# A change to a kernel

A Trainium2 kernel in raw Bass. Each change is traced through the code before it is run; then its result is given, and at the end why.

## The inputs

From the reference program:

~~~python
D_MODEL = 1024
BATCH = 1
SEQ = 256
DEPTH = 4
N_MIXERS = 3
PLE_DIM = 256
D_FF = 2816
EPS = 1e-6
HG_HEADS = 8
HG_DK = D_MODEL // HG_HEADS
HG_DV = D_MODEL // HG_HEADS
HG_CHUNK = 64
ML_HEADS = 4
ML_DQK = D_MODEL // 2 // ML_HEADS
ML_DV = D_MODEL // ML_HEADS
ML_CHUNK = 64
ML_GATE_CAP = 15.0
SW_HEADS = 16
SW_KV_HEADS = 4
SW_GROUP = SW_HEADS // SW_KV_HEADS
SW_HD = 64
WINDOW = 128
SW_BLOCK = 128
N_A = (DEPTH + 2) // 3
N_B = (DEPTH + 1) // 3
N_C = DEPTH // 3
DEPTH_2 = 1
HEAD_DIM = 64
BRANCH_WIDTH = D_MODEL // 2
A_GROUPS = ((128, 1), (512, 4), (2048, 16))
A_HEADS = BRANCH_WIDTH // HEAD_DIM
B_HEADS = BRANCH_WIDTH // HEAD_DIM
B_KV_HEADS = B_HEADS // 4
M_HEADS = 4
M_HEAD_DIM = BRANCH_WIDTH // M_HEADS
N_MEM = 256
GRID_W = 64
ROPE_THETA = 10000.0
Q_BLOCK = 128
NORM_EPS = 1e-6
NEG_INF = -1e30
N_BRANCHES = 3
A_QKV = 3 * len(A_GROUPS) * A_HEADS * HEAD_DIM
B_Q = B_HEADS * HEAD_DIM
B_KV = B_KV_HEADS * HEAD_DIM
M_Q = M_HEADS * M_HEAD_DIM
def setup_inputs(seed=0):
    out = dict(first_inputs(seed))
    for name, value in second_inputs(seed + 1).items():
        if name != "x":
            out[name + "_2"] = value
    return out
def setup_inputs(seed=0):
    import zlib
    import numpy as np
    out = dict(_drawn_inputs(seed))
    spreads = {}
    factors = {'hg_g_norm': 3.362,
     'ml_norm': 6.156,
     'sw_q_norm': 8.0,
     'sw_k_norm': 8.0,
     'sw_sinks': 117.573,
     'b_merge_2': 3.172,
     'q_norm_2': 3.883,
     'k_norm_2': 14.668,
     'g_mem_2': 9.524,
     'w_br_a_2': 3.67,
     'g_post_2': 5.481}
    for name, (base, spread) in spreads.items():
        noise = np.random.default_rng([zlib.crc32(name.encode()), seed]).standard_normal(out[name].shape)
        drawn = base * np.exp(spread * noise) if base else spread * noise
        out[name] = __import__('jax').numpy.asarray(drawn.astype(out[name].dtype))
    for name, factor in factors.items():
        out[name] = (out[name] * factor).astype(out[name].dtype)
    return out
~~~

## The kernel

This version passes the check below. Parts that the changes do not touch are left out, as marked.

~~~python
from contextlib import ExitStack
import numpy as np
import concourse.bass as bass
from concourse import mybir
F32 = mybir.dt.float32
F32R = mybir.dt.float32r
U8 = mybir.dt.uint8
ALU = mybir.AluOpType
ACT = mybir.ActivationFunctionType
AX_X = mybir.AxisListType.X
P = 128
T = 256
TB = T // P
D_MODEL = 1024
# ... lines 15 to 36 left out
UNIT = 2048
RAW = 4
SPLIT = 3
BANKS = 4
# ... lines 41 to 44 left out
KINDS = {
    "ffn": dict(units=HCH + STEPS, banks=HCH, norms=1, resid=KC, hidden=HCH, acc=1),
    "ple": dict(units=5, banks=4, norms=1, resid=KC, ple=1),
    "hg": dict(units=20, banks=20, norms=1, resid=KC, hg=1, wide=2),
    "ml": dict(units=16, banks=16, norms=1, resid=KC, ml=1, wide=2),
    "sw": dict(units=10, banks=10, norms=1, resid=KC, sw=1),
    "second": dict(units=55, banks=49, norms=1, resid=KC, second=1, wide=5),
# ... lines 52 to 282 left out
def build(nc, phases, x_t, p_t, mem_t, weights, smalls_d, post_rows, c_common, c_levels, c_swa, c_second, out):
    begin = starts(phases)
    NU = begin[-1]["units"]
    with ExitStack() as ctx:
# ... lines 287 to 302 left out
        rcol = sb("rcol", [P, 4])
# ... lines 304 to 309 left out
        S = sb("scratch", [P, 18176])
# ... lines 311 to 318 left out
        def chunks(at, n, t=T):
# ... lines 320 to 327 left out
        weights_used = sem("weights_used")
        bank_read = sem("bank_read")
        wide_block = sem("wide_block")
# ... lines 331 to 365 left out
        def at(i, what):
            return begin[i].get(what, 0)
# ... lines 368 to 372 left out
        def bank(e, ring=BANKS):
            return ps[:, e % ring, :]
        def pair_of(e, ring=BANKS):
            return bank(e, ring).rearrange("p (c t) -> p c t", c=2)
# ... lines 377 to 399 left out
        def norm_bank(i):
            return bank(at(i, "banks") + 3) if phases[i][0] == "ple" else ps[:, 7, :]
# ... lines 402 to 411 left out
        FFN_T = [chunks(UNIT + T + 2 * T * i, 2) for i in range(2)]
# ... lines 413 to 417 left out
        HG_V = S[:, 3 * UNIT:4 * UNIT].rearrange("p (b f) -> p b f", b=TB)
# ... lines 419 to 436 left out
        ATT_SW = (ATT_2[0] + [S[:, 0:1024]], ATT_2[1])
# ... lines 438 to 478 left out
        def quad_groups(Q, K, V, pairs, window):
            out = []
            for quad in range(pairs):
                for n in range(TB):
                    k0 = P if window and n == 0 else 0
                    g = dict(slots=4, width=256, k0=k0, scale=HD ** -0.5, scores=[], values=[], quad=quad, n=n)
                    for hh in range(4):
# ... lines 486 to 489 left out
                        g["scores"].append((slot * 256 + k0, T - k0, Q[r, c, n * P:(n + 1) * P], K[r, quad // 2, keys]))
# ... lines 491 to 494 left out
        def memory_groups():
            out = []
            for n in range(TB):
                g = dict(slots=4, width=256, k0=0, scale=P ** -0.5, scores=[], values=[], n=n)
                for h in range(M_HEADS):
                    g["scores"].append((h * 256, 256, SE_QM[:, h, n * P:(n + 1) * P], SE_KM[:, h, :]))
# ... lines 501 to 504 left out
        def dilated_groups(half):
            out = []
            QA, KA, VA = SE_A[half]
            for hp in range(2):
                for n in range(TB):
                    g = dict(slots=2, width=512, k0=0, scale=HD ** -0.5, scores=[], values=[], masked=True, hp=hp, n=n)
                    own_block = slice(n * P, (n + 1) * P)
                    for a, col, keys in ((0, 0, slice(0, T)), (1, 256, own_block), (2, 384, own_block)):
                        for h in range(2):
                            r, c = head_half(h), 2 * a + hp
                            g["scores"].append((512 * h + col, keys.stop - keys.start, QA[r, c, own_block], KA[r, c, keys]))
# ... lines 516 to 530 left out
        ATT = "scores bias exp probs turned pt out taken"
        own = []
        for i, (kind, _) in enumerate(phases):
            names = {"hg": "lbdiff lbexp sig forget qsilu qk blank diag level masked copied o sq sums logs rs gate prod",
                     "ml": "wif gates lin soft row cols ucol bcast arg exp scores w num den guard gexp nrm h sq sums rs done gate prod",
                     "sw": "sq sums rs qk",
                     "second": "xfinal memhi memready memsq memsum memsums memrs memcols sq sums rs x rot swapped roped gate gated mhi mlo merge merged high low post fsq fin frs turned vturn rows"
# ... lines 538 to 571 left out
        def _(pool):
# ... lines 573 to 587 left out
            for i, (kind, layer) in enumerate(phases):
# ... lines 589 to 591 left out
                elif kind == "hg":
                    pool.wait_ge(weights_used, at(i, "units") + 1)
# ... lines 594 to 605 left out
        def _(pe):
# ... lines 607 to 611 left out
            def project(n, e, a, operand_ready=None, by=1, ring=BANKS, besides={}, order=range(KC)):
                pe.wait_ge(weights_split, n + 1)
                pe.wait_ge(bank_read, e + 1 + BANKS - ring)
                for place, k in enumerate(order):
                    if place in besides:
                        besides[place]()
                    if operand_ready:
                        pe.wait_ge(operand_ready[0], operand_ready[1] + place // by + 1)
                    for half in range(2):
                        wc = slice(k * 256 + half * P, k * 256 + (half + 1) * P)
                        for j, (l, r) in enumerate(passes(n % SPLIT, a, k, wc, slice(0, T), True)):
                            last = nc.tensor.matmul(bank(e, ring)[:, half * T:(half + 1) * T], l, r,
                                                    start=(place == 0 and j == 0 and half == 0),
                                                    stop=(place == KC - 1 and j == 2), skip_group_check=True)
                last.then_inc(weights_used, 1)
            def project_tokens(n, e, a, ring=BANKS, besides={}):
                pe.wait_ge(weights_split, n + 1)
                pe.wait_ge(bank_read, e + 1 + BANKS - ring)
                for b in range(TB):
                    for k in range(KC):
                        if k % 2 == 0 and 4 * b + k // 2 in besides:
                            besides[4 * b + k // 2]()
                        wc = slice(k * 256, (k + 1) * 256)
                        for j, (l, r) in enumerate(passes(n % SPLIT, a, k, wc, slice(b * P, (b + 1) * P), False)):
                            last = nc.tensor.matmul(bank(e, ring)[:, b * T:(b + 1) * T], l, r,
                                                    start=(k == 0 and j == 0), stop=(k == KC - 1 and j == 2))
                last.then_inc(weights_used, 1)
            def project_wide(n, e, a, part, ring=BANKS, besides={}, operand_ready=None):
                pe.wait_ge(weights_split, n + 1)
                for b in range(TB):
                    if part == 0:
                        pe.wait_ge(bank_read, e + b + 1 + BANKS - ring)
                    for place in range(4):
                        k = 4 * part + place
                        if 4 * b + place in besides:
                            besides[4 * b + place]()
# ... lines 648 to 650 left out
                        for j, (l, r) in enumerate(passes(n % SPLIT, a, k, wc, slice(b * P, (b + 1) * P), False)):
                            last = nc.tensor.matmul(bank(e + b, ring), l, r, start=(k == 0 and j == 0),
                                                    stop=(k == KC - 1 and j == 2))
                    if part == 1 and b == 0:
                        last.then_inc(wide_block, 1)
                last.then_inc(weights_used, 1)
            def rows(n, a, slot, first, last_unit, cleared=None, finished=None):
# ... lines 658 to 669 left out
                last.then_inc(weights_used, 1)
# ... lines 671 to 691 left out
            def ffn(i):
                n0, e0, h0 = at(i, "units"), at(i, "banks"), at(i, "hidden")
                x0 = KC * i
                def up(j, operand_ready=None, parts=False):
# ... lines 696 to 710 left out
                    last.then_inc(weights_used, 1)
                def up_in_rows(j):
# ... lines 713 to 726 left out
                    last.then_inc(weights_used, 1)
# ... lines 728 to 740 left out
                def first_down():
# ... lines 742 to 749 left out
                    last.then_inc(weights_used, 1)
                def down(d):
# ... lines 752 to 764 left out
                    last.then_inc(weights_used, 1)
# ... lines 766 to 777 left out
            def ple(i):
# ... lines 779 to 782 left out
                project(n0 + 1, e0, XG, (xg_ready, x0), besides={6: lambda: norm_sums(i)}, order=arrival(i))
                project(n0 + 2, e0 + 1, XG)
                project(n0 + 3, e0 + 2, XG)
                pe.wait_ge(rstd_ready, i + 1)
                if phases[i + 1:i + 2] == [("second", 0)]:
                    pe.wait_ge(own[i + 1]["memrs"], 1)
                    project(n0 + 4, e0 + 3, XG)
# ... lines 790 to 793 left out
                for half in range(2):
                    if half:
                        pe.wait_ge(bank_read, e0 + 2 + 5)
                    for k in range(KC):
                        wc = slice(k * 256 + half * P, k * 256 + (half + 1) * P)
                        for j, (l, r) in enumerate(passes(n % SPLIT, XG, k, wc, slice(0, T), True)):
                            last = nc.tensor.matmul(bank(e0 + 3 - half)[:, half * T:(half + 1) * T], l, r,
                                                    start=(k == 0 and j == 0), stop=(k == KC - 1 and j == 2),
                                                    skip_group_check=True)
                    last.then_inc(weights_used if half else ple_half, 1)
            def mixer_head(i):
                n0, e0 = at(i, "units"), at(i, "banks")
                project(n0, e0, XG, (xg_ready, KC * i), order=arrival(i))
                project(n0 + 1, e0 + 1, XG)
                norm_sums(i)
                project(n0 + 2, e0 + 2, XG)
                token_columns(i)
                project(n0 + 3, e0 + 3, XG)
            def w_out(i, n, e):
                for u in range(4):
                    project(n + u, e + u, MO, (mo_ready, 4 * rcols(i)) if u == 0 else None, by=2)
            def w_out_by_halves(i, n, e):
                ready = 4 * rcols(i)
                for part in range(2):
                    for u in range(2):
# ... lines 819 to 821 left out
                        for k in range(4 * part, 4 * part + 4):
                            if u == 0:
                                pe.wait_ge(mo_ready, ready + k // 2 + 1)
                            for half in range(2):
                                wc = slice(k * 256 + half * P, k * 256 + (half + 1) * P)
                                for j, (l, r) in enumerate(passes((n + u) % SPLIT, MO, k, wc, slice(0, T), True)):
                                    last = nc.tensor.matmul(bank(e + u)[:, half * T:(half + 1) * T], l, r,
                                                            start=(k == 0 and j == 0 and half == 0),
                                                            stop=(k == KC - 1 and j == 2), skip_group_check=True)
                        if part == 1:
                            last.then_inc(weights_used, 1)
                for u in range(2, 4):
                    project(n + u, e + u, MO)
            def hg(i):
# ... lines 836 to 838 left out
                for u in range(4, 8):
                    project(n0 + u, e0 + u, XG)
                def diagonal():
                    pe.wait_ge(bank_read, e0 + 8 + 4)
                    pe.wait_ge(m["forget"], 4)
# ... lines 844 to 880 left out
                def outputs():
# ... lines 882 to 884 left out
                    for h in range(HG_HEADS):
                        o = ps[:, 4 + h // 2, (h % 2) * T:(h % 2 + 1) * T]
                        v = HG_V[:, :, h * P:(h + 1) * P]
# ... lines 888 to 903 left out
                project_wide(n0 + 8, e0 + 8, XG, 0, ring=2)
                diagonal()
                level(0)
                project_wide(n0 + 9, e0 + 8, XG, 1, ring=2)
                level(1)
                project_wide(n0 + 10, e0 + 10, XG, 0, ring=2, besides={5: lambda: level(2)})
                project_wide(n0 + 11, e0 + 10, XG, 1, ring=2, besides={2: lambda: level(3)})
                level(4)
                project(n0 + 12, e0 + 12, XG, ring=2, besides={5: lambda: level(5)})
                project(n0 + 13, e0 + 13, XG, ring=2, besides={2: lambda: level(6), 6: across})
                project(n0 + 14, e0 + 14, XG, ring=2,
                        besides={2: outputs, 3: lambda: both_sums(0), 6: lambda: both_sums(2)})
                project(n0 + 15, e0 + 15, XG, ring=2)
                pe.wait_ge(m["logs"], 4)
                w_out_by_halves(i, n0 + 16, e0 + 16)
            def ml(i):
# ... lines 920 to 939 left out
                for h in range(ML_HEADS):
                    nc.tensor.matmul(ps[:, h, 0:T], ML_K[:, h, 0:P], ML_Q[:, h, :], start=True, stop=True)
                    nc.tensor.matmul(ps[:, h, T:T + P], ML_K[:, h, P:T], ML_Q[:, h, P:T],
                                     start=True, stop=True).then_inc(m["scores"], 1)
# ... lines 944 to 972 left out
                for u in range(8, 12):
                    project(n0 + u, e0 + u, XG)
                w_out(i, n0 + 12, e0 + 12)
            def group_steps(g0, groups):
                def scores(g):
                    if g >= len(groups):
                        return
                    pe.wait_ge(att["exp"], g0 + g)
                    if "ready" in groups[g]:
                        pe.wait_ge(*groups[g]["ready"])
                    for col, n, q, k in groups[g]["scores"]:
                        last = nc.tensor.matmul(ps[:, 3 + col // 512, col % 512:col % 512 + n], q, k, start=True, stop=True)
                    last.then_inc(att["scores"], 1)
# ... lines 986 to 1007 left out
                return scores, turn, values
            def attention(g0, groups, bufs):
                PR, PT = bufs
                def scores(g):
                    if g >= len(groups):
                        return
                    G = groups[g]
                    first_bank = 2 * ((g + 1) % 2) if g else 6
                    if g >= 2:
                        pe.wait_ge(att["exp"], g0 + g - 1)
                    for s in range(G["slots"]):
                        head = grouped_head(2 * G["quad"] + s % 2, s // 2)
                        o = ps[:, first_bank + s // 2, s % 2 * 256 + G["k0"]:(s % 2 + 1) * 256]
                        for j, (slope, distance) in enumerate(sw_bias(head, G["k0"])):
                            nc.tensor.matmul(o, slope, distance, start=(s % 2 == 0 and j == 0), stop=False,
                                             skip_group_check=True)
                    if "ready" in G:
                        pe.wait_ge(*G["ready"])
                    for at_, n, q, k in G["scores"]:
                        o = ps[:, first_bank + at_ // 512, at_ % 512:at_ % 512 + n]
                        last = nc.tensor.matmul(o, q, k, start=False, stop=True, skip_group_check=True)
                    last.then_inc(att["scores"], 1)
# ... lines 1030 to 1049 left out
                return scores, turn, values
            def sw(i):
# ... lines 1052 to 1061 left out
                project(n0 + 4, e0 + 4, XG)
# ... lines 1063 to 1065 left out
                scores, turn, values = attention(att_before(i), groups, ATT_SW)
                def first_scores():
                    pe.wait_ge(m["rs"], 4)
                    pe.wait_ge(phase_consts, 16)
                    scores(0)
                    sums(4)
                pe.wait_ge(bank_read, e0 + 4 + 4)
                project_tokens(n0 + 5, e0 + 5, XG, besides={5: first_scores, 6: lambda: scores(1)})
                pe.wait_ge(bank_read, e0 + 6 + 4)
                for g in range(7):
                    scores(g + 2)
# ... lines 1077 to 1080 left out
                def w_out_part(u, chunks_):
# ... lines 1082 to 1085 left out
                    for k in chunks_:
                        if u == 0:
                            pe.wait_ge(mo_ready, 4 * rcols(i) + k // 2 + 1)
                        for half in range(2):
                            wc = slice(k * 256 + half * P, k * 256 + (half + 1) * P)
                            for j, (l, r) in enumerate(passes(n % SPLIT, MO, k, wc, slice(0, T), True)):
                                last = nc.tensor.matmul(bank(e)[:, half * T:(half + 1) * T], l, r,
                                                        start=(k == 0 and j == 0 and half == 0),
                                                        stop=(k == KC - 1 and j == 2), skip_group_check=True)
                    if chunks_[-1] == KC - 1:
                        last.then_inc(weights_used, 1)
# ... lines 1097 to 1104 left out
                for u in range(2, 4):
                    project(n0 + 6 + u, e0 + 8 + u, MO)
# ... lines 1107 to 1109 left out
            def second(i):
                m = own[i]
                n0, e0 = at(i, "units"), at(i, "banks")
                project(n0, e0, MO, (m["memready"], 0))
                project(n0 + 1, e0 + 1, MO)
                norm_sums(i)
                pe.wait_ge(m["memrs"], 1)
                for b in range(TB):
                    last = nc.tensor.matmul(ps[:, 4, T + b:T + b + 1], SE_RMEM[0:1, b * P:(b + 1) * P], ones[0:1, 0:1],
                                            start=True, stop=True)
                last.then_inc(m["memcols"], 1)
                project_wide(n0 + 2, e0 + 2, MO, 0)
                token_columns(i)
                project_wide(n0 + 3, e0 + 2, MO, 1)
                project(n0 + 4, e0 + 4, XG, (xg_ready, KC * i))
                project(n0 + 5, e0 + 5, XG)
                project(n0 + 6, e0 + 6, XG)
                def flat(v):
                    return v.rearrange("p c t -> p (c t)")
                def b_sums():
                    for p in range(3):
                        pe.wait_ge(m["sq"], p + 1)
                        n = SE_B[p].shape[1]
                        nc.tensor.matmul(ps[:, 5 + p, 0:n * T], halves, flat(SE_SQ[:, 2 * p:2 * p + n]),
                                         start=True, stop=True).then_inc(m["sums"], 1)
                    for b in range(TB):
                        last = nc.tensor.transpose(ps[:, 4, b * P:(b + 1) * P], SE_KVB[:, 1, b * P:(b + 1) * P], ident)
                    last.then_inc(m["vturn"], 1)
                def b_rotations():
                    for p in range(3):
# ... lines 1140 to 1146 stand in the diff
                for G in first[2:]:
                    G["ready"] = (m["roped"], 3)
                for half in range(2):
                    u0 = 9 + 9 * half
                    groups = dilated_groups(0) if half else first
                    scores, turn, values = group_steps(att_before(i, 2 * half), groups)
                    if not half:
                        scores(0)
                    first_scores = group_steps(att_before(i, 2 + half), dilated_groups(half))[0]
                    for u in range(9):
                        n, e = n0 + u0 + u, e0 + u0 + u
                        if u < 6:
                            project(n, e, XG, ring=2, besides={2: b_rotations} if u + half == 0 else {})
                        elif u < 8:
                            project_wide(n, e - u % 2, XG, u % 2, ring=2)
                        else:
                            project_tokens(n, e, XG, ring=2)
                        if u == 7:
# ... lines 1165 to 1178 stand in the diff
                    for u in range(4):
                        if br == 0 and u == 1:
                            pe.wait_ge(bank_read, e0 + 33 + 4)
                        project(n + u, e + u, XG)
                    if br == 0:
                        banks_clear(att_before(i, 4))
                    pe.wait_ge(m["mlo"], br + 1)
                    rows(n + 4, MO, 4 * (br % 2), True, False, cleared=(m["merged"], 4 * br - 3, 1) if br else None)
                    rows(n + 5, MO, 4 * (br % 2) + 2, False, True, finished=m["rows"])
                    n, e = n + 6, e + 4
                def turn_x(u):
                    pe.wait_ge(m["merged"], 9 + u)
                    for c in (2 * u, 2 * u + 1):
                        for r in range(RES):
                            cols = slice(r // 2 * T + c % 2 * P, r // 2 * T + (c % 2 + 1) * P)
                            last = nc.tensor.matmul(ps[head_half(r), 4 + u, cols], token_order(x[:, c])[:, r], ident,
                                                    start=True, stop=True)
                    last.then_inc(m["turned"], 1)
                project_wide(n, e, XG, 0, operand_ready=m["low"], besides={1: lambda: turn_x(0), 2: lambda: turn_x(1)})
                project_wide(n + 1, e, XG, 1, operand_ready=m["low"])
                project_wide(n + 2, e + 2, XG, 0)
                project_wide(n + 3, e + 2, XG, 1)
                turn_x(2)
                turn_x(3)
            pe.wait_ge(idle_operand, 1)
            for _ in range(IDLE_STEPS):
# ... lines 1205 to 1209 left out
        def _(act):
            def high(m):
                if m >= NU:
                    return
                act.wait_ge(raw_full[m % RAW], 16 * (m // RAW + 1))
                if m >= SPLIT:
                    act.wait_ge(weights_used, m + 1 - SPLIT)
                nc.scalar.copy(w_hi[:, m % SPLIT, :], raw[:, m % RAW, :]).then_inc(weights_hi, 1)
            def norm(i, early, besides=None):
# ... lines 1219 to 1223 left out
                if i == 0:
                    high(SPLIT - 1)
                high(early)
                if besides and i:
                    besides()
# ... lines 1229 to 1234 left out
                if besides and i == 0:
                    besides()
# ... lines 1237 to 1241 left out
            def ffn(i):
                n0, e0, h0 = at(i, "units"), at(i, "banks"), at(i, "hidden")
                def small(j):
                    act.wait_ge(weights_used, n0 + j + 1)
# ... lines 1246 to 1251 left out
                for j in range(HCH):
                    if 1 < j < HCH - 1:
                        small(j)
                    if j:
                        high(n0 + j + SPLIT)
                    gate = FFN_T[j % 2][:, 0]
                    act.wait_ge(up_scaled, h0 + j + 1)
                    nc.scalar.activation(gate, gate, ACT.Silu).then_inc(silu_ready, 1)
# ... lines 1260 to 1263 left out
                for d in range(STEPS):
                    high(n0 + HCH + d + SPLIT)
# ... lines 1266 to 1271 left out
            def ple(i):
# ... lines 1273 to 1279 left out
                if to_second:
                    nc.scalar.activation(SE_RMEM, SE_RMEM, ACT.Exp, scale=-0.5).then_inc(own[i + 1]["memrs"], 1)
                    for u in range(4):
                        if u < 3:
                            high(n0 + 1 + u + SPLIT)
# ... lines 1285 to 1287 left out
                        if u == 3:
                            high(n0 + 1 + u + SPLIT)
# ... lines 1290 to 1292 left out
                def operand_high(part, *chunks_):
                    act.wait_ge(ple_added, 5 * at(i, "ple") + part + 1)
                    for c in chunks_:
                        nc.scalar.activation(operands(i + 1)[0][0][:, c], x[:, c], ACT.Copy,
                                             scale=gain(next_gain(i + 1), c)).then_inc(x_updated, 1)
                for u in range(3):
                    act.wait_ge(bank_read, e0 + u + 5)
                    sigmoid(PLE_T[:, 2 * u:2 * u + 2])
                    high(n0 + 1 + u + SPLIT)
# ... lines 1302 to 1304 left out
                high(n0 + 4 + SPLIT)
# ... lines 1306 to 1309 left out
            def gates_out(i, m, unit, e, value, func):
                for u in range(4):
                    if u < 3:
                        high(unit + u + SPLIT)
                    act.wait_ge(bank_read, e + u + 5)
                    pair = value[:, 2 * u:2 * u + 2]
                    nc.scalar.activation(pair, pair, func).then_inc(m["gate"], 1)
                    act.wait_ge(m["prod"], u + 1)
                    nc.scalar.copy(mo_hi[:, 2 * u:2 * u + 2], OUT[:, 2 * u:2 * u + 2]).then_inc(mo_high, 1)
                    if u == 3:
                        high(unit + u + SPLIT)
                for u in range(4, 8):
                    high(unit + u + SPLIT)
            def hg(i):
                m = own[i]
                n0, e0 = at(i, "units"), at(i, "banks")
                if phases[i][1] > 0:
                    act.wait_ge(m["lbdiff"], 1)
                    nc.scalar.activation(tiny[:, 16:48], tiny[:, 16:48], ACT.Exp).then_inc(m["lbexp"], 1)
                norm(i, n0 + SPLIT)
                for u in range(4):
                    act.wait_ge(bank_read, e0 + u + 5)
                    k, f = HG_K[:, 2 * u:2 * u + 2], HG_F[:, 2 * u:2 * u + 2]
                    nc.scalar.activation(f, k, ACT.Sigmoid)
                    nc.scalar.activation(k, k, ACT.Sigmoid, scale=-1.0).then_inc(m["sig"], 1)
                    if u:
                        high(n0 + u + SPLIT)
                for u in range(4, 8):
                    high(n0 + u + SPLIT)
# ... lines 1339 to 1346 stand in the diff
                    act.wait_ge(m["level"], 2 * l + 2)
                    A = ps[:, level_bank(l):level_bank(l) + 2, :].rearrange("p b (g t) -> p (b g) t", t=HD)
                    for n in range(P // (2 * w)):
                        s = slice(2 * w * n, 2 * w * n + w)
                        ins = nc.scalar.copy(HG_AT[s, :, s.stop:s.stop + w], A[s, :, n * w:(n + 1) * w])
                    ins.then_inc(m["copied"], 1)
                def gate(u):
                    act.wait_ge(bank_read, e0 + 12 + u + 5)
                    pair = HG_GATE[:, 2 * u:2 * u + 2]
                    nc.scalar.activation(pair, pair, ACT.Silu).then_inc(m["gate"], 1)
                def logs():
                    for p in range(4):
                        act.wait_ge(m["sums"], p + 1)
                        ins = nc.scalar.activation(HG_RS[:, 2 * p:2 * p + 2].rearrange("p c t -> p (c t)"),
                                                   ps[:, 2 + p % 2, :], ACT.Ln, bias=EPSB, scale=1.0 / P)
                        ins.then_inc(m["logs"], 1)
                def root(p):
                    act.wait_ge(m["logs"], p + 1)
                    r = HG_RS[:, 2 * p:2 * p + 2]
                    nc.scalar.activation(r, r, ACT.Exp, scale=-0.5).then_inc(m["rs"], 1)
                def operand(u):
                    act.wait_ge(m["prod"], u + 1)
                    nc.scalar.copy(mo_hi[:, 2 * u:2 * u + 2], OUT[:, 2 * u:2 * u + 2]).then_inc(mo_high, 1)
                copy_rectangles(4)
                copy_rectangles(5)
                gate(0)
                high(n0 + 12 + SPLIT)
# ... lines 1374 to 1378 left out
                gate(1)
                high(n0 + 13 + SPLIT)
# ... lines 1381 to 1387 left out
                high(n0 + 14 + SPLIT)
# ... lines 1389 to 1392 left out
                gate(2)
                gate(3)
                operand(2)
                operand(3)
                high(n0 + 15 + SPLIT)
                for u in range(16, 20):
                    high(n0 + u + SPLIT)
            def ml(i):
# ... lines 1401 to 1403 left out
                for u in range(1, 8):
                    high(n0 + u + SPLIT)
# ... lines 1406 to 1430 left out
            def group_steps(g0, groups):
                def exps(g):
# ... lines 1433 to 1438 left out
                    scores = ps[:, 3:5, :].rearrange("p b t -> p (b t)")
                    for s in range(G["slots"]):
                        part = slice(s * G["width"], (s + 1) * G["width"])
                        p = SE_P[:, part]
                        last = nc.scalar.activation(p, p if "masked" in G else scores[:, part], ACT.Exp, bias=t[:, 4 + s:5 + s],
# ... lines 1444 to 1482 left out
            def sw(i):
# ... lines 1484 to 1504 left out
                for p in range(4):
                    square(p)
                    if p:
                        high(n0 + p + SPLIT)
# ... lines 1509 to 1523 left out
                high(n0 + 4 + SPLIT)
                copies(7)
                operand(3)
                high(n0 + 5 + SPLIT)
                for u in range(4):
                    high(n0 + 6 + u + SPLIT)
            def second(i):
# ... lines 1531 to 1533 left out
                for u in range(1, 4):
                    high(n0 + u + SPLIT)
                for p in range(3):
# ... lines 1537 to 1539 left out
                    high(n0 + 4 + p + SPLIT)
# ... lines 1541 to 1549 left out
                high(n0 + 7 + SPLIT)
                high(n0 + 8 + SPLIT)
                for half in range(2):
# ... lines 1553 to 1555 left out
                    for u in range(9):
                        high(n0 + 9 + 9 * half + u + SPLIT)
# ... lines 1558 to 1562 left out
                def fill(br):
                    if br == 2:
                        act.wait_ge(weights_used, n0 + 39)
# ... lines 1566 to 1568 left out
                for u in range(6):
                    high(n0 + 27 + u + SPLIT)
                    act.wait_ge(bank_read, e0 + 27 + u + 5)
                    t = SE_GATE[u % 2]
                    nc.scalar.activation(t, t, ACT.Silu).then_inc(m["gate"], 1)
# ... lines 1574 to 1579 left out
                for br in range(3):
                    for u in range(4):
                        high(n + u + SPLIT)
# ... lines 1583 to 1589 left out
                    high(n + 4 + SPLIT)
                    if br == 2:
                        for u in range(4):
                            act.wait_ge(m["merged"], 8 + u + 1)
                            nc.scalar.copy(xg_hi[:, 2 * u:2 * u + 2], SE_MERGED[:, 2 * u:2 * u + 2]).then_inc(m["high"], 1)
                    high(n + 5 + SPLIT)
                    n, e = n + 6, e + 4
                nc.scalar.activation(tiny[:, 90:91], EPSB, ACT.Sqrt)
                w = at(i, "wide") + 3
                high(n + SPLIT)
                for p in range(2):
                    for b in range(TB):
                        act.wait_ge(*((weights_used, n + 2 * p + 2) if b else (wide_block, w + p + 1)))
                        nc.scalar.activation(SE_YSQ[:, b, 512 * p:512 * (p + 1)], bank(e + 2 * p + b), ACT.Square,
# ... lines 1604 to 1613 left out
            for i in range(1, SPLIT - 1):
                high(i)
# ... lines 1616 to 1619 left out
        def _(dve):
# ... lines 1621 to 1626 left out
            def low(m):
                if m >= NU:
                    return
                dve.wait_ge(weights_hi, m + 1)
                V.tensor_tensor(w_lo[:, m % SPLIT, :], raw[:, m % RAW, :], w_hi[:, m % SPLIT, :].bitcast(F32),
                                ALU.subtract).then_inc(weights_split, 1)
            def row(v, n):
                return v.unsqueeze(1).broadcast_to([P, n, T])
            def pair(e, fixed=False):
                return (ps[:, e, :] if fixed else bank(e)).rearrange("p (c t) -> p c t", c=2)
# ... lines 1637 to 1640 left out
            def norm(i, early, besides=None):
# ... lines 1642 to 1646 left out
                if besides:
                    besides()
# ... lines 1649 to 1675 left out
            def scale(n, e, dst, ring=BANKS):
                dve.wait_ge(weights_used, n + 1)
                V.tensor_tensor(dst, pair(e % ring, True), row(rstd[:], 2), ALU.mult).then_inc(bank_read, 1)
            def scale_tokens(n, e, dst, col, ring=BANKS):
                dve.wait_ge(weights_used, n + 1)
                for b in range(TB):
                    ins = V.tensor_scalar(dst[:, b], pair(e % ring, True)[:, b], rcol[:, col + b:col + b + 1], None,
                                          ALU.mult)
                ins.then_inc(bank_read, 1)
            def scale_wide(n, e, w, b, dst, col, ring=BANKS):
                dve.wait_ge(*((weights_used, n + 2) if b else (wide_block, w + 1)))
                V.tensor_scalar(dst[:, b], bank(e + b, ring), rcol[:, col + b:col + b + 1], None,
                                ALU.mult).then_inc(bank_read, 1)
            def columns(i):
                dve.wait_ge(rcol_sums, rcols(i) + 1)
                link(V.tensor_copy(rcol[:, 0:2], norm_bank(i)[:, 256:258]))
            def ffn(i):
# ... lines 1693 to 1733 left out
                def fold_small(u):
                    dve.wait_ge(weights_used, n0 + HCH + STEPS - 3 + (u == 0))
# ... lines 1736 to 1742 left out
                for place, u in enumerate(LATE):
                    if u == 0:
                        dve.wait_ge(acc_ready, at(i, "acc") + 1)
                    else:
                        dve.wait_ge(weights_used, n0 + HCH + STEPS - (u != 1))
# ... lines 1748 to 1754 left out
            def ple(i):
# ... lines 1756 to 1801 left out
                dve.wait_ge(weights_used, n0 + 5)
# ... lines 1803 to 1807 left out
            def memory_operand(i, c0, n):
                ready = own[i + 1]
                if c0 == 0:
                    dve.wait_ge(p_loaded, 16 * (at(i, "ple") + 2))
                    dve.wait_ge(weights_used, at(i, "units") + 1)
# ... lines 1813 to 1818 left out
            def tail(i, m, unit, e, gate, value):
# ... lines 1820 to 1823 left out
                for u in range(4):
                    g, v, o = gate[:, 2 * u:2 * u + 2], value[:, 2 * u:2 * u + 2], OUT[:, 2 * u:2 * u + 2]
# ... lines 1826 to 1830 left out
                    dve.wait_ge(m["gate"], u + 1)
# ... lines 1832 to 1835 left out
            def residual(i, unit, e, banks_on=0):
                for u in range(4):
                    dve.wait_ge(weights_used, unit + u + 1)
# ... lines 1839 to 1869 left out
            def hg(i):
# ... lines 1871 to 1874 left out
                for u in range(4):
# ... lines 1876 to 1885 left out
                    ins.then_inc(m["forget"], 1)
# ... lines 1887 to 1897 left out
                def grow(l):
                    w = LEVELS[l]
                    for half in range(2):
                        part = slice(1024 * half, 1024 * (half + 1))
                        t = HG_TOTAL[l][:, 1024 // w * half:1024 // w * (half + 1)].rearrange("p (n a) -> p n a", a=2)
                        q, k = upper(HG_PQ[:, part], w), lower(HG_SUFFIX[:, part], w)
                        n = q.shape[1]
                        dve.wait_ge(m["level"], 2 * l + half + 1)
                        V.tensor_tensor(q, q, t[:, :, 0:1].broadcast_to([P, n, w]), ALU.mult)
                        V.tensor_tensor(k, k, t[:, :, 1:2].broadcast_to([P, n, w]), ALU.mult).then_inc(m["qk"], 1)
                def take_diagonal():
                    dve.wait_ge(m["diag"], 1)
                    dve.wait_ge(m["blank"], 1)
                    for t in range(2):
                        r = slice(t * HD, (t + 1) * HD)
                        A = ps[r, 2:4, :].rearrange("p b (g t) -> p (b g) t", t=HD)
                        ins = V.tensor_tensor(HG_AT[r, :, r], A, ident[r, r].unsqueeze(1).broadcast_to([HD, 16, HD]),
                                              ALU.mult)
                    ins.then_inc(m["masked"], 1)
                def take(l):
                    w = LEVELS[l]
                    dve.wait_ge(m["level"], 2 * l + 2)
                    dve.wait_ge(m["masked"], l + 1)
                    A = ps[:, level_bank(l):level_bank(l) + 2, :].rearrange("p b (g n w) -> p (b g) n w", n=HD // w, w=w)
                    mask = levels[:, l * HD:(l + 1) * HD].rearrange("p (n w) -> p n w", w=w)
                    to = HG_AT.rearrange("p g (n a w) -> p g n a w", a=2, w=w)[:, :, :, 1, :]
                    V.copy_predicated(to, mask.unsqueeze(1).broadcast_to([P, 16, HD // w, w]), A).then_inc(m["masked"], 1)
                def normalise(p):
                    two = slice(2 * p, 2 * p + 2)
                    dve.wait_ge(m["rs"], p + 1)
                    g = S_HGN + phases[i][1] // 3
                    return V.scalar_tensor_tensor(OUT[:, two], pair(4 + p, True), smalls[:, g:g + 1], HG_RS[:, two],
                                                  ALU.mult, ALU.mult)
                def multiply_gate(p):
                    two = slice(2 * p, 2 * p + 2)
                    dve.wait_ge(m["gate"], p + 1)
                    V.tensor_tensor(OUT[:, two], OUT[:, two], HG_GATE[:, two], ALU.mult).then_inc(m["prod"], 1)
                def low_part(u):
# ... lines 1936 to 1944 stand in the diff
                    scale(n0 + u, e0 + u, HG_Q[:, 2 * (u - 4):2 * (u - 4) + 2])
                    low(n0 + u + SPLIT)
                    if u == 4:
                        dve.wait_ge(m["forget"], 4)
                        totals(0)
                    elif u == 5:
                        totals(1)
                        totals(2)
                    elif u == 6:
                        totals(3)
                        totals(4)
                        totals(5)
# ... lines 1957 to 1982 stand in the diff
                low(n0 + 13 + SPLIT)
                gate(2)
                link(normalise(0))
                multiply_gate(0)
                link(normalise(1))
                multiply_gate(1)
                low_part(0)
                low_part(1)
                low(n0 + 14 + SPLIT)
                gate(3)
                normalise(2)
                link(normalise(3))
                multiply_gate(2)
                multiply_gate(3)
                low_part(2)
                low_part(3)
                low(n0 + 15 + SPLIT)
                residual(i, n0 + 16, e0 + 16)
            def ml(i):
                m = own[i]
                n0, e0 = at(i, "units"), at(i, "banks")
                g = next_gain(i)
                V.tensor_tensor(tiny[:, 0:64].rearrange("p (j k g) -> p j k g", j=2, g=4),
                                smalls[:, S_WIF:S_WIF + 64].rearrange("p (k j g) -> p j k g", j=2, g=4),
                                smalls[:, g:g + KC].unsqueeze(1).unsqueeze(3).broadcast_to([P, 2, KC, 4]),
                                ALU.mult).then_inc(m["wif"], 1)
# ... lines 2009 to 2011 left out
                for u in range(8):
# ... lines 2013 to 2017 left out
                    elif u % 2:
                        p = (u - 4) // 2
                        for b in range(TB):
                            scale_wide(n0 + u - 1, e0 + u - 1, at(i, "wide") + p, b, ML_V[:, :, 512 * p:512 * (p + 1)], 0)
# ... lines 2022 to 2046 left out
                for h in range(ML_HEADS):
# ... lines 2048 to 2050 left out
                    dve.wait_ge(m["scores"], h + 1)
# ... lines 2052 to 2071 left out
            def group_steps(g0, groups, place):
                def stats(g):
                    return tiny[:, 32 * (g % 3):32 * (g % 3) + 32]
                def logits(g):
# ... lines 2076 to 2080 left out
                    dve.wait_ge(att["scores"], g0 + g + 1)
# ... lines 2082 to 2088 left out
                    V.tensor_scalar(t[:, 4:4 + n], t[:, 0:n], -G["scale"], None, ALU.mult).then_inc(att["bias"], 1)
# ... lines 2090 to 2100 left out
                def take(g):
                    if not 0 <= g < len(groups):
                        return
                    dve.wait_ge(att["out"], g0 + g + 1)
                    dst, r, n = place(groups[g])
                    V.tensor_copy(dst, ps[r, 7, 0:n * P].rearrange("p (c t) -> p c t", t=P)).then_inc(att["taken"], 1)
                return logits, probs, take
            def attention(g0, groups, bufs, out):
                PR = bufs[0]
                def logits(g):
# ... lines 2111 to 2115 left out
                    dve.wait_ge(att["scores"], g0 + g + 1)
# ... lines 2117 to 2124 left out
                    link(V.scalar_tensor_tensor(mx, sink, 1.0 / G["scale"], mx, ALU.mult, ALU.max))
                    V.scalar_tensor_tensor(sx, sink, 1.0 / G["scale"], mx, ALU.mult, ALU.subtract)
                    V.tensor_scalar(t[:, 4:4 + n], t[:, 0:n], -G["scale"], None, ALU.mult).then_inc(att["bias"], 1)
# ... lines 2128 to 2138 left out
                def take(g):
                    dve.wait_ge(att["out"], g0 + g + 1)
                    dst, r, n = out(groups[g])
                    V.tensor_copy(dst, ps[r, 6 + g % 2, 0:n * P].rearrange("p (c t) -> p c t", t=P)).then_inc(att["taken"], 1)
                return logits, probs, take
# ... lines 2144 to 2147 left out
            def sw(i):
# ... lines 2149 to 2164 left out
                logits, probs, take = attention(
# ... lines 2166 to 2177 left out
                for g in range(1, 5):
                    probs(g)
                    logits(g + 2)
                    take(g - 1)
# ... lines 2182 to 2184 left out
                take(4)
                low_part(0)
                low_part(1)
                take(5)
                probs(7)
                low_part(2)
                take(6)
                low(n0 + 4 + SPLIT)
                take(7)
# ... lines 2194 to 2196 left out
            def second(i):
# ... lines 2198 to 2205 left out
                for u in range(2):
                    dve.wait_ge(weights_used, n0 + u + 1)
# ... lines 2208 to 2211 left out
                link(V.tensor_copy(rcol[:, 2:4], ps[:, 4, T:T + 2]))
                for u in range(2, 4):
                    if u == 3:
                        dve.wait_ge(rstd_ready, i + 1)
                        columns(i)
                        for b in range(TB):
                            scale_wide(n0 + 2, e0 + 2, at(i, "wide"), b, SE_VM, 2)
# ... lines 2219 to 2255 left out
                for half in range(2):
                    u0 = 9 + 9 * half
                    QA, KA, VA = SE_A[half]
                    if half:
                        logits, probs, take = group_steps(att_before(i, 2), dilated_groups(0), place_a(0))
                    else:
                        logits, probs, take = group_steps(att_before(i, 0), memory_and_b(), place)
# ... lines 2263 to 2267 left out
                    for u in range(9):
                        n, e = n0 + u0 + u, e0 + u0 + u
                        if u < 6:
                            scale(n, e, SE_X[u % 2], ring=2)
                        elif u == 7:
                            for b in range(TB):
                                scale_wide(n - 1, e - 1, at(i, "wide") + 1 + half, b, VA[:, :, 0:512], 0, ring=2)
                        elif u == 8:
                            scale_tokens(n, e, VA[:, :, 512:768], 0, ring=2)
# ... lines 2277 to 2279 left out
                        take(u - 1)
# ... lines 2281 to 2297 left out
                logits, probs, take = group_steps(att_before(i, 3), dilated_groups(1), place_a(1))
                for u in range(6):
                    t = SE_GATE[u % 2]
                    c = 4 * BRANCHES[u // 2] + 2 * (u % 2)
                    scale(n0 + 27 + u, e0 + 27 + u, t, ring=2)
                    take(u - 1)
                    low(n0 + 27 + u + SPLIT)
                    logits(u + 1)
                    dve.wait_ge(m["gate"], u + 1)
# ... lines 2307 to 2312 left out
                def merged_low(u):
                    dve.wait_ge(m["high"], u + 1)
                    V.tensor_tensor(xg_lo[:, 2 * u:2 * u + 2], SE_MERGED[:, 2 * u:2 * u + 2],
                                    xg_hi[:, 2 * u:2 * u + 2].bitcast(F32), ALU.subtract).then_inc(m["low"], 1)
                for br in range(3):
# ... lines 2318 to 2326 left out
                    for u in range(4):
                        t, two = SE_GATES[:, 2 * u:2 * u + 2], SE_MERGED[:, 2 * u:2 * u + 2]
                        dve.wait_ge(m["merge"], 4 * br + u + 1)
                        dve.wait_ge(*((m["rows"], 3 * br + u + 1) if u < 3 else (weights_used, n + 6)))
# ... lines 2331 to 2344 left out
                for p in range(2):
                    cols = slice(512 * p, 512 * (p + 1))
                    for b in range(TB):
# ... lines 2348 to 2350 left out
                        V.tensor_tensor(SE_Y[:, b, cols], bank(e + 2 * p + b), SE_POST[:, cols],
# ... lines 2352 to 2363 left out
            V.memset(rcol[:], 0.0).then_inc(bank_read, 4)
# ... lines 2365 to 2384 left out
def kernel(**inputs):
# ... lines 2386 to 2397 left out
    tokens = np.empty((T, D_MODEL), np.float32)
    tokens[residue_order()] = got.transpose(1, 0, 2).reshape(T, D_MODEL)
    return tokens.reshape(1, T, D_MODEL)
~~~

## The check

Each version is built for the chip and then run in the instruction-level simulator with its race detector on. The run must end, and the outputs must be finite and agree with the reference within bounds. A version can fail by a data race, a semaphore race, a deadlock, NaN or inf, wrong values, a read of memory that it has not written, or a refusal by the build. The simulator fills memory that was never written with NaN and refuses most reads of bytes that still belong to an earlier tile.

## Change 1, to the kernel above

~~~diff
--- before.py
+++ after.py
@@ -1140,7 +1140,7 @@
                         pe.wait_ge(m["x"], p + 1)
                         n = SE_B[p].shape[1]
                         nc.tensor.matmul(ps[:, 5 + p, 0:n * T], rot32, flat(SE_B[p]), start=True, stop=True).then_inc(m["rot"], 1)
-                project(n0 + 7, e0 + 7, XG, besides={3: b_sums})
+                project(n0 + 7, e0 + 7, XG, besides={5: b_sums})
                 project(n0 + 8, e0 + 8, XG)
                 pe.wait_ge(bank_read, e0 + 9 + 4)
                 first = memory_and_b()
@@ -1165,14 +1165,14 @@
                             pe.wait_ge(m["roped"], 9 + 6 * half)
                             first_scores(0)
                         values(u - 1)
+                        scores(u + 1)
                         turn(u)
-                        scores(u + 1)
                 scores, turn, values = group_steps(att_before(i, 3), dilated_groups(1))
                 for u in range(6):
                     project(n0 + 27 + u, e0 + 27 + u, XG, ring=2)
                     values(u - 1)
+                    scores(u + 1)
                     turn(u)
-                    scores(u + 1)
                 n, e = n0 + 33, e0 + 33
                 pe.wait_ge(att["bias"], att_before(i, 4))
                 for br in range(3):
@@ -1339,8 +1339,17 @@
                     act.wait_ge(bank_read, e0 + u + 5)
                     q = HG_Q[:, 2 * (u - 4):2 * (u - 4) + 2]
                     nc.scalar.activation(q, q, ACT.Silu).then_inc(m["qsilu"], 1)
-                for u in range(8, 12):
-                    high(n0 + u + SPLIT)
+                def tokens(p, b):
+                    n, e = n0 + 8 + 2 * p, e0 + 8 + 2 * p
+                    act.wait_ge(*((weights_used, n + 2) if b else (wide_block, at(i, "wide") + p + 1)))
+                    nc.scalar.activation(HG_V[:, b, 512 * p:512 * (p + 1)], bank(e + b, 2), ACT.Copy,
+                                         scale=rcol[:, b:b + 1]).then_inc(bank_read, 1)
+                act.wait_ge(m["forget"], 4)
+                for p in range(2):
+                    high(n0 + 8 + 2 * p + SPLIT)
+                    tokens(p, 0)
+                    tokens(p, 1)
+                    high(n0 + 9 + 2 * p + SPLIT)
                 def copy_rectangles(l):
                     w = LEVELS[l]
                     act.wait_ge(m["masked"], 1 + MASKED)
@@ -1936,9 +1945,6 @@
                     dve.wait_ge(mo_high, 4 * rcols(i) + u + 1)
                     V.tensor_tensor(mo_lo[:, 2 * u:2 * u + 2], OUT[:, 2 * u:2 * u + 2],
                                     mo_hi[:, 2 * u:2 * u + 2].bitcast(F32), ALU.subtract).then_inc(mo_ready, 1)
-                def tokens(p, b):
-                    scale_wide(n0 + 8 + 2 * p, e0 + 8 + 2 * p, at(i, "wide") + p, b, HG_V[:, :, 512 * p:512 * (p + 1)], 0,
-                               ring=2)
                 def gate(u):
                     scale(n0 + 12 + u, e0 + 12 + u, HG_GATE[:, 2 * u:2 * u + 2], ring=2)
                 for u in range(4, 8):
@@ -1957,26 +1963,22 @@
                     if u > 4:
                         queries(u - 5)
                 queries(3)
+                take_diagonal()
+                grow(0)
+                take(0)
+                grow(1)
                 low(n0 + 8 + SPLIT)
-                grow(0)
-                take_diagonal()
-                take(0)
-                tokens(0, 0)
-                tokens(0, 1)
+                grow(2)
+                take(1)
+                grow(3)
                 low(n0 + 9 + SPLIT)
-                grow(1)
-                take(1)
-                grow(2)
+                take(2)
+                grow(4)
+                take(3)
                 low(n0 + 10 + SPLIT)
-                take(2)
-                grow(3)
-                take(3)
-                tokens(1, 0)
-                tokens(1, 1)
-                low(n0 + 11 + SPLIT)
-                grow(4)
                 grow(5)
                 gate(0)
+                low(n0 + 11 + SPLIT)
                 low(n0 + 12 + SPLIT)
                 grow(6)
                 gate(1)
~~~

### Trace

1. The diff, hunk by hunk.
 - PE `second`: `b_sums` moves from place 3 to place 5 of `project(n0 + 7, ...)`; it writes banks 4 to 7 and uses `sq`, `sums`, `vturn`.
 - PE `second`, two loops: `scores(u + 1)` is issued before `turn(u)`; banks 3 and 4, `att["exp"]`, `att["scores"]`.
 - ACT `hg`: new `tokens(p, b)` reads `bank(e + b, 2)` and `rcol`, writes `HG_V`, increments `bank_read`; a wait on `forget` is added and the `high` calls for units n0+11 to n0+14 are placed around it.
 - DVE `hg`: `tokens` is removed.
 - DVE `hg`: `take_diagonal`, `grow`, `take`, `low` are reordered; `low(n0 + 11 + SPLIT)` moves from before `grow(4)` to after `gate(0)`.

2. `b_sums` at place 5. Could it wait on something only a later PE instruction supplies? It waits `m["sq"]` up to 3, the squares of the B projections, units n0+4 to n0+6, all issued before unit n0+7. `project` calls `besides[place]` for any place 0 to 7, so key 5 is used. The same instructions run slightly later, still before `project(n0 + 8, ...)`. This closes.

3. `scores(u + 1)` before `turn(u)`. It waits `att["exp"] >= g0 + u + 1`, the exp of group u. For u = 0 that is exp(0), which needs scores(0) and the logits, not turn(0). On a masked group the DVE reads the score banks first and ACT then exponentiates `SE_P`, so the same wait covers both readers. The `ready` wait for group 2 is `roped >= 3`, met at u = 1; `b_rotations` was issued at unit u = 0, and `values(0)` still precedes `scores(2)`. For u = 7 of half 0, with two memory groups and four quad groups, `scores(8)` returns. The bodies of `turn` and `probs` are left out; no printed line makes exp(u) or `roped` depend on turn(u). Nothing is found.

4. New ACT operands. ACT reads PSUM and writes SBUF, with a per-partition `[P, 1]` scale; legal. `rcol` was written by the DVE in `columns`; the call in `hg` is left out, and `act.wait_ge(m["forget"], 4)` waits on later DVE work. The bank is complete by `wide_block` at `w + p + 1` for b = 0, and by `weights_used` n0+10 or n0+12 for b = 1. The reader of `HG_V`, `outputs`, runs inside unit n0+14, which needs `weights_split` n0+15, hence `low(n0+14)`, hence `high(n0+14)`, issued on ACT after `tokens(1, 1)`. ACT is strict FIFO by the Trainium skill's TensorE page. That read is covered.

5. DVE order: is there a cycle? `take_diagonal` needs `diag`, after unit n0+8, which needs earlier lows (the u = 4..7 loop covers n0+7 to n0+10). `grow(0)` waits `level` 1 and 2; `grow(1)` waits 3 and 4, after unit n0+9. `low(n0+11)` then needs `high(n0+11)`, before ACT's `tokens(0, 0)`. `grow(2)` needs level(2) inside unit n0+10, whose bank waits e0+13 and e0+14 are fed by ACT's two first tokens. `grow(3)` needs unit n0+11: low(n0+11) is done. `low(n0+12)`, `grow(4)`, `low(n0+13)`, `grow(5)` (level(5), inside n0+12, split n0+13 done) and `gate(0)` follow. Unit n0+13 needs low(n0+13), done; only n0+14 needs the moved low. No cycle appears.

6. `bank_read` now has two incrementing engines. It starts at 4, so value e+4 is meant to say that banks numbered below e are read.
 - Handover into ACT: before `tokens(0, 0)`, ACT waited `bank_read >= e0 + 7 + 5` for the query at u = 7, so all DVE scales have counted. Closed.
 - tokens (0,0), (0,1), (1,0), (1,1) raise it to e0+13, 14, 15, 16 in ACT order.
 - Handover back: DVE `gate(0)` adds one. Is it ordered after `tokens(1, 1)`?

7. `gate(0)` is `scale(n0 + 12, e0 + 12, ..., ring=2)`, which waits `weights_used >= n0 + 13`. Unit n0+12 on PE waited `bank_read >= e0 + 12 + 1 + 2 = e0 + 15`, covering only tokens up to (1,0). It also waited `weights_split` n0+13, so `high(n0+12)`, which is `high(n0 + 9 + 0 + SPLIT)`, before `tokens(1, 0)`. DVE's preceding `low(n0 + 10 + SPLIT)` needs `high(n0+13)`, the p = 1 `high(n0 + 8 + 2 + SPLIT)`, also before `tokens(1, 0)`.

8. Could another line supply the order? `take(0)` to `take(3)` and `grow(5)` wait on `level` and `masked`; the diagonal and `take` raise `masked` on DVE, while `copy_rectangles` raises `copied` on ACT. Level bodies are left out; the printed level(5) chain up to here runs between PE and DVE. The old place of `low(n0 + 11 + SPLIT)` would have waited on `high(n0+14)`, issued after `tokens(1, 1)`; now it follows `gate(0)`. So `gate(0)` has no printed order against `tokens(1, 1)`.

9. The wait affected: `project(n0 + 13, e0 + 13, ring=2)` waits `bank_read >= e0 + 13 + 1 + 2 = e0 + 16`. From e0+15 that value is reached either by `tokens(1, 1)` or by `gate(0)`. If `gate(0)` counts first, PE writes bank (e0+13)%2, the bank of e0+11, while ACT may still read it. ACT's own `gate(0)` wait, e0+17, needs both increments and is sound. DVE `gate(1)` follows `low(n0+14)`, so it is ordered.

10. Weighing. Steps 2 to 5 close or show no fault. Step 9 is a wait that increments of two unordered engines can meet; typical timing favours the token copy by the length of unit n0+12, so values would likely stay right and no hang is expected, but the race detector goes by order, not duration. The bank overwrite is the consequence of the same fault. The forecast is a semaphore race on `bank_read`.

Verdict before the run: it fails with a semaphore race (chance of passing: 13 in 100).

### Result

The version failed with a semaphore race.

~~~text
SemaphoreRace: DVE (I-21452) increments semaphore 111:bank_read from 38 to 39 and is not ordered after PE (I-2241)'s wait for it >= 38, which can be met by Activation (I-18139) (incremented it to 38) and also by this update: on hardware the wait may pass after either.
~~~

## Trying a fix

Step 9 found this. With `e0 = 22`, PE's wait for 38 is unit `n0 + 13`'s `e0 + 16`; Activation's 38 is `tokens(1, 1)`; DVE's 39 is `gate(0)`. A DVE wait for `e0 + 16` supplies the missing order and keeps the moved `low`.

~~~diff
--- before.py
+++ after.py
@@ -1978,4 +1978,5 @@
                 low(n0 + 10 + SPLIT)
                 grow(5)
+                dve.wait_ge(bank_read, e0 + 16)
                 gate(0)
                 low(n0 + 11 + SPLIT)
~~~

Before `gate(0)`, only `tokens(1, 1)` can raise `bank_read` to `e0 + 16`, so the DVE increment now follows every increment that PE counted. ACT needs only unit `n0 + 11` and lows already issued, so no deadlock is expected. The remaining risk is a second fault hidden by this one, in the reordered level steps, left-out uses of `rcol` and `HG_V`, or the PE hunks; likely none. Chance of passing: 77 in 100.

The patched version passed the check.

The run confirms the cure for the check; the patched version was not run on a chip. The one wait puts `gate(0)` behind `tokens(1, 1)`, which is the missing order, and keeps the whole change. It gives up any overlap between those two. The value `e0 = 22` follows from reading the message's 38 as `e0 + 16`; the phase starts themselves are left out. By step 8, putting `low(n0 + 11 + SPLIT)` back before `gate(0)` would supply the order too, but it would take back that move and was not run. No run tested the PE hunks or the reordered level steps alone.

## Why change 1 failed

The rule is that an increment which a wait did not count must be ordered after that wait or after the increments it counted. Before the change DVE did both `tokens` and `gate(0)`, so its queue order protected the count.

A chip could meet the fault too (not run): if `gate(0)` counts before `tokens(1, 1)`, PE can write bank (e0+13)%2 while ACT still reads it for e0+11. The Trainium skill's PSUM page says such a collision raises an error and returns wrong data.

The trace in hindsight. The forecast was right. Steps 7 to 9 decided it, and they hold. Step 10's guess that timing favours the token copy agrees with the run, where Activation's increment came first. Step 4's ordering of `rcol` and step 3's account of `roped` and the groups rest partly on left-out lines; the patched version, which keeps those edits and passes, settles them for the check. Step 8 also rests on level bodies that are left out; the message shows that they supplied no order.

To carry over. When work that counts on a shared semaphore moves to another engine, check for each wait on it that every increment which the wait does not count is ordered after that wait or after the increments that it counts. Look also for an order that a relocated line, here `low`, would have supplied.
